# A change to a kernel

A Trainium2 kernel in raw Bass. Each change is traced through the code before it is run; then its result is given, and at the end why.

## The inputs

From the reference program:

~~~python
D_MODEL = 1024
BATCH = 1
SEQ = 512
DEPTH = 1
HEAD_DIM = 64
N_DIFF_HEADS = 4
DIFF_V_DIM = 2 * HEAD_DIM
N_SB_HEADS = 8
DIFF_QK_WIDTH = N_DIFF_HEADS * 2 * HEAD_DIM
DIFF_V_WIDTH = N_DIFF_HEADS * DIFF_V_DIM
SB_WIDTH = N_SB_HEADS * HEAD_DIM
MIX_WIDTH = DIFF_V_WIDTH + SB_WIDTH
QKV_WIDTH = 2 * DIFF_QK_WIDTH + DIFF_V_WIDTH + 3 * SB_WIDTH
QKV_SPLITS = (DIFF_QK_WIDTH, 2 * DIFF_QK_WIDTH, 2 * DIFF_QK_WIDTH + DIFF_V_WIDTH,
              2 * DIFF_QK_WIDTH + DIFF_V_WIDTH + SB_WIDTH,
              2 * DIFF_QK_WIDTH + DIFF_V_WIDTH + 2 * SB_WIDTH)
D_FF = 2816
CONV_WIDTH = 3
N_BUCKETS = 32
MAX_DISTANCE = 128
Q_BLOCK = 128
RMS_EPS = 1e-6
GRID_W = 64
CTX_LEN = 256
N_Q_HEADS = 8
N_KV_HEADS = 2
GROUP = N_Q_HEADS // N_KV_HEADS
WINDOW = 128
BLOCK = 128
ROPE_THETA = 10000.0
N_FOURIER_GROUPS = 4
FOURIER_GROUP_CH = 128
FOURIER_W = N_FOURIER_GROUPS * FOURIER_GROUP_CH
Q_W = N_Q_HEADS * HEAD_DIM
KV_W = N_KV_HEADS * HEAD_DIM
EPS = 1e-6
NEG = -1e30
def setup_inputs(seed=0):
    out = dict(first_inputs(seed))
    for name, value in second_inputs(seed + 1).items():
        if name != "x":
            out[name + "_2"] = value
    return out
def setup_inputs(seed=0):
    import zlib
    import numpy as np
    out = dict(_drawn_inputs(seed))
    spreads = {}
    factors = {'lambda_q1': 3.856,
     'lambda_k1': 2.799,
     'lambda_q2': 23.482,
     'conv_b': 6.78,
     'ctx_2': 3.563,
     'b_mod_2': 6.204,
     'g_pre1_2': 6.377,
     'g_post1_2': 6.934,
     'g_pre2_2': 4.413,
     'g_post2_2': 6.575,
     'sink_2': 8.0,
     'conv_b_2': 42.199}
    for name, (base, spread) in spreads.items():
        noise = np.random.default_rng([zlib.crc32(name.encode()), seed]).standard_normal(out[name].shape)
        drawn = base * np.exp(spread * noise) if base else spread * noise
        out[name] = __import__('jax').numpy.asarray(drawn.astype(out[name].dtype))
    for name, factor in factors.items():
        out[name] = (out[name] * factor).astype(out[name].dtype)
    return out
~~~

## The kernel

This version passes the check below. Parts that the changes do not touch are left out, as marked.

~~~python
import math
import numpy as np
import concourse.bass as bass
from concourse import mybir
T = 512
D = 1024
NF = 22
EPS = 1e-6
LAM_INIT = 0.2
NEG = -1e30
ZCAP = 320.0
SBNEG = -1e5
# ... lines 13 to 18 left out
COL = {}
# ... lines 20 to 24 left out
_CC = [("ident", 128), ("ones", 128), ("tri", 128), ("blk", 128), ("sbmask", 512), ("mlow", 128), ("mhigh", 128),
# ... lines 26 to 28 left out
for _n, _w in _CC:
# ... lines 30 to 39 stand in the diff
_at = 0
for _n, _w in _STREAM:
    CH[_n] = _at
    _at += _w
NCHUNK = _at
def build(nc, a, out):
    f32, f32r, bf16 = mybir.dt.float32, mybir.dt.float32r, mybir.dt.bfloat16
# ... lines 47 to 53 stand in the diff
    assert base <= nc.sbuf_usable_end, base
    def at(name, region, off, shape, dt=f32):
        return nc.alloc_sbuf_tensor_at(name, shape, dt, offset=R[region] + off).ap()
# ... lines 57 to 65 stand in the diff
    ones = at("ones", "K", kk + 512, [128, 128])
# ... lines 67 to 69 left out
    mrow = at("mrow", "K", kk + 2048, [4, 512])
# ... lines 71 to 77 left out
    def vc(name, i=0, n=1):
        lo = COL[name][0]
        return vec[:, lo + i:lo + i + n]
    epsc, onec = small[:, 0:1], small[:, 1:2]
# ... lines 82 to 88 stand in the diff
    amx, anm, asum, ask, atot, arc = (small[:, 192 + 4 * i:196 + 4 * i] for i in range(6))
    rtok = small[:, 216:220]
    nsink = small[:, 220:228]
    G_a, G_b, G_c, G_d, G_r, G_s = (at(n, "G", 2048 * i, [128, T])
                                    for i, n in enumerate(("G_a", "G_b", "G_c", "G_d", "G_r", "G_s")))
# ... lines 94 to 103 left out
    Z = [at(f"Z{i}", "G", 4096 * i, [128, 2, T]) for i in range(3)]
# ... lines 105 to 115 left out
    onesr = at("onesr", "M", 23040, [128, 128], f32r)
    sbr = at("sbr", "X", 11264, [128, T])
    sbt = at("sbt", "X", 13312, [128, T])
    BW = at("BW", "H", 0, [128, 4, 512])
    DL = [at(f"DL{i}", "H", 8192 + 4096 * i, [128, 2, 512]) for i in range(3)]
    DW = [at(f"DW{i}", "H", 20480 + 2048 * i, [128, 512]) for i in range(2)]
# ... lines 122 to 129 stand in the diff
          at("mw11", "A", 14336, [128, 4, 1024])]
    ACTV = at("ACTV", "A", 0, [128, NF, T])
    C = [at(f"C{i}", "M", 2048 * i, [128, T]) for i in range(4)]
    sacc = at("sacc", "M", 6144, [128, T])
    d_at = [("M", 8192), ("M", 12288), ("H", 0), ("H", 4096)]
# ... lines 135 to 168 left out
    PS = nc.alloc_psum_tensor("PS", [128, 8, T], f32).ap()
# ... lines 170 to 174 left out
    RS = {n: i + 1 for i, n in enumerate(("x", "p0", "s", "ctx", "p1", "n0", "p2", "n1", "p3"))}
    STAT = {n: i + 1 for i, n in enumerate(("x", "p0", "s", "p1", "p2", "p3"))}
    def source(i):
        name = [n for n, _ in _STREAM if CH[n] <= i][-1]
        n = i - CH[name]
# ... lines 180 to 216 stand in the diff
        return Hhi[:, k, 128 * tq:128 * tq + 128], Hlo[:, k, 128 * tq:128 * tq + 128]
    def mixt(k):
        return Mhi[:, k, :], Mlo[:, k, :]
    def products(e, o, lhs, rhs, first, last):
        e.matmul(o, lhs[0], rhs[0], start=first, stop=False)
# ... lines 222 to 228 stand in the diff
            last.then_inc(q["w_done"], 1)
        return last
    def group_product(e, i0, x, x_hi_lo):
        for k in range(8):
# ... lines 233 to 239 stand in the diff
    x_hi_lo_at = {"h_lo": 0}
# ... lines 241 to 254 left out
    def sync_program(e):
        ld = [0]
        def const(name, dst, lo, hi):
            e.dma_start(dst, a["consts"][:, lo:hi]).then_inc(q["l_ones" if name == "ones" else "l_masks"], 16)
# ... lines 259 to 261 left out
        e.dma_start(X[:, 0:2, :], a["x"][:, 0:2, :]).then_inc(q["l_x0"], 16)
        load_to(e, ld, 4)
        for i in range(1, 4):
            e.dma_start(X[:, 2 * i:2 * i + 2, :], a["x"][:, 2 * i:2 * i + 2, :]).then_inc(q[f"l_x{i}"], 16)
        load_to(e, ld, 5)
        const("ident", ident, *CCOL["ident"])
# ... lines 268 to 295 stand in the diff
                    ).then_inc(q["l_c2"], 16)
        e.dma_start(ccs, a["consts"][:, CCOL["cc"][0]:CCOL["sc"][1]]).then_inc(q["l_c2"], 16)
# ... lines 298 to 304 stand in the diff
        for c in range(8):
            e.wait_ge(q["x_new"], 24 + c + 1)
            e.dma_start(out[:, c, :], X[:, c, :]).then_inc(q["l_out"], 16)
        e.wait_ge(q["l_out"], 128)
        e.nop().then_inc(q["end"], 1)
    def tensor_program(e):
        def mod_group_part(g, ks, bank):
            for k in ks:
                last = e.matmul(PS[0:2, bank, :], csil[:, 2 * k:2 * k + 2],
                                mw[g][:, k // 2, 512 * (k % 2):512 * (k % 2) + 512], start=k == 0, stop=k == 7)
# ... lines 315 to 324 stand in the diff
        e.matmul(PS[:, 1, 0:2], ones, lprod, start=True, stop=True).then_inc(q["lam_mm"], 1)
        e.wait_ge(q["setup_act"], 2)
        group_product(e, CH["w_sq"], hx, "h_lo")
        e.wait_ge(q["x_acc"], 7)
        e.matmul(PS[:, 7, :], ones, G_s, start=True, stop=True).then_inc(q["stat"], 1)
# ... lines 330 to 332 left out
        for j in range(4):
# ... lines 334 to 339 left out
            chunk_product(e, CH["w_sk"] + j, hx, 4 + j % 2)
# ... lines 341 to 344 left out
            last = e.transpose(PS[:, 7, 128 * i:128 * i + 128], r1[:, 128 * i:128 * i + 128], ident)
# ... lines 346 to 352 stand in the diff
                        last = products(e, PS[:, banks[tq], :], hx_tok(k, tq), whalf(i0 + kc, j), k == 0, k == 7)
# ... lines 354 to 358 left out
        def sb_scores(s):
            j, kb, w = sb_geom(s)
            e.wait_ge(q["ks_ev"], j + 1)
            if s:
                e.wait_ge(q["sb_z"], s)
# ... lines 364 to 367 left out
            last.then_inc(q["sb_qk"], 1)
# ... lines 369 to 383 left out
        def sb_values(s):
# ... lines 385 to 391 left out
                                start=kb == 3, stop=kb == 0, skip_group_check=True)
# ... lines 393 to 398 stand in the diff
# ... lines 399 to 402 left out
        v_product(CH["w_dv"], [4, 5, 6, 7])
        e.wait_ge(q["const_hi"], 2)
        e.wait_ge(q["l_masks"], 64)
        for tick in range(18):
            if tick < 16:
# ... lines 408 to 411 left out
                if tick % 2 == 0:
                    if n >= 2:
                        e.wait_ge(q["qk_ev"], n - 1)
# ... lines 415 to 419 left out
            if tick >= 6 and tick % 4 == 2:
                if tick == 6:
                    e.wait_ge(q["vd"], 2)
# ... lines 423 to 428 stand in the diff
# ... lines 429 to 432 left out
            elif s == 0:
                e.wait_ge(q["sb_z"], 16)
                e.wait_ge(q["qk_ev"], 8)
# ... lines 436 to 448 left out
        def d_values(s):
            h, qb = s // 4, s % 4
            e.wait_ge(q["d_wt"], s + 1)
            if qb == 0:
                e.wait_ge(q["head_v"], 4 + h) if h else e.wait_ge(q["head_ln"], 4)
            for i in range(qb + 1):
# ... lines 455 to 522 stand in the diff
        for k in range(8):
            e.wait_ge(q["h_lo"], 8 + k + 1)
            if k == 7:
# ... lines 526 to 536 stand in the diff
            e.matmul(PS[:, 7, 0:256], ones, G_abcd[2 + c % 2][:, 0:256], start=c == 0,
# ... lines 538 to 544 stand in the diff
# ... lines 545 to 549 left out
# ... lines 550 to 556 stand in the diff
                    last = products(e, PS[:, o, :], wtile(i0 + f, o), (Dhi[f % 4], Dlo[f % 4]), f == 0, False)
                last.then_inc(q["w_done"], 1)
            for o in range(8):
# ... lines 560 to 566 stand in the diff
# ... lines 567 to 569 left out
        down(0, CH["w_down"], [(q["up_u"], 43), (q["up_u"], 44), (q["up_u"], 39), (q["up_u"], 40), (q["up_u"], 41),
# ... lines 571 to 576 left out
        def squares_sum(layer, c, bank, sq):
            e.wait_ge(q["sq_a"], 8 * layer + c + 1)
            e.matmul(PS[:, bank, :], ones, sq[c % 4], start=c == 0, stop=c == 7).then_inc(q["sq_mm"], 1)
        def hcx(k):
            return HChi[:, k, :], HClo[:, k, :]
        cK, cV = CH["w_kv2"], CH["w_kv2"] + 1
        e.wait_ge(q["p_y"], 13)
        for c in range(8):
            squares_sum(0, c, 3, sq_a)
            if c == 1:
                e.wait_ge(q["hc_lo"], 8)
# ... lines 588 to 594 stand in the diff
                last = products(e, PS[:, 5, 128 * tq:128 * tq + 128], x, wtile(cV, k), k == 0, k == 7)
# ... lines 596 to 608 stand in the diff
# ... lines 609 to 684 left out
        def a_values(s):
# ... lines 686 to 689 left out
            if s:
# ... lines 691 to 696 stand in the diff
# ... lines 697 to 707 left out
        for tick in range(37):
# ... lines 709 to 720 left out
        for n in range(16):
# ... lines 722 to 727 left out
# ... lines 728 to 734 stand in the diff
# ... lines 735 to 762 left out
        for o in range(8):
            if o == 0:
# ... lines 765 to 771 stand in the diff
                last = products(e, PS[:, o % 5, :], wtile(CH["w_out2"] + o, k), (MGhi[:, k, :], MGlo[:, k, :]),
# ... lines 773 to 777 left out
# ... lines 778 to 783 stand in the diff
        mod_columns(11, 2, 4)
        e.wait_ge(q["p_y"], 24)
        for k in range(8):
# ... lines 787 to 793 stand in the diff
        def up2_free(n):
# ... lines 795 to 801 stand in the diff
# ... lines 802 to 805 left out
    def scalar_program(e):
        hs = [0]
        def split_to(n):
            hi_to(e, hs, n)
        def act(o, i, func, sem, **kw):
            return e.activation(o, i, func, **kw).then_inc(q[sem], 1)
# ... lines 812 to 839 left out
        for tq in range(4):
            e.wait_ge(q["v_tq"], tq + 1) if tq < 3 else e.wait_ge(q["w_done"], CH["w_sv"] + 4)
# ... lines 842 to 845 left out
        def sb_logs(s):
            j, kb, w = sb_geom(s)
            lb, z, hi = lbuf(j, kb), Z[s % 3], lparts(j, kb)[0]
            e.wait_ge(q["sb_z"], s + 1)
# ... lines 850 to 863 left out
        def head_out(n, bank, r, v, done, count):
            e.wait_ge(q[done], count)
# ... lines 866 to 870 left out
        def head_norm(n, bank, r, v, dim):
            e.wait_ge(q["head_st"], n + 1)
            act(r, PS[:, bank, :], ACT.Ln, "head_ln", bias=epsc, scale=1.0 / dim)
            e.wait_ge(q["head_ln"], n + 1)
# ... lines 875 to 880 left out
        for tq in range(4):
            e.wait_ge(q["v_tq"], 3 + tq + 1) if tq < 3 else e.wait_ge(q["w_done"], CH["w_dv"] + 4)
            act(VD[:, tq, :], PS[:, 4 + tq, :], ACT.Identity, "vd", scale=rtok[:, tq:tq + 1])
        for tick in range(16):
# ... lines 885 to 902 left out
        def d_turned(s):
# ... lines 904 to 907 left out
# ... lines 908 to 932 stand in the diff
# ... lines 933 to 939 left out
        def post_chunk(layer, c, bank, done, count):
            e.wait_ge(q[done], count)
# ... lines 942 to 968 left out
        def prep_hi(layer, i0, f):
            e.wait_ge(q["up_act" if layer == 0 else "up2_act"], f + 1)
            if f >= 4:
                e.wait_ge(q["w_done"], i0 + f - 3)
            elif f >= 2:
                e.wait_ge(q["w_done"], i0)
# ... lines 975 to 977 left out
        def ctx_step(i):
# ... lines 979 to 987 left out
            elif i >= 10:
# ... lines 989 to 991 left out
                if c == 0:
                    e.wait_ge(q["gains"], 2)
# ... lines 994 to 1002 left out
        for n in range(2 * NF):
# ... lines 1004 to 1010 left out
            act(C[n % 4], G_abcd[n % 2], ACT.Identity, "up_m", bias=vc("cb", n // 2 + NF * (n % 2)),
                scale=vc("cw", 88 + n // 2 + NF * (n % 2)))
# ... lines 1013 to 1044 left out
        def normed(layer, bank, shift):
            rstd(G_r, bank, T, q["sq_mm"], 8 * layer + 8, f"n{layer}")
            for c in range(8):
                e.wait_ge(q["n_v"], 8 * layer + c + 1)
                if c == 0:
                    e.wait_ge(q["w_done"], CH["w_kv2"] if layer == 0 else CH["w_up2"])
# ... lines 1051 to 1063 left out
        for tq in range(4):
            e.wait_ge(q["v2_mm"], tq + 1) if tq < 3 else e.wait_ge(q["w_done"], CH["w_q2"] + 3)
            act(V2[:, tq, :], PS[:, 4 + tq % 2 * 3, 0:128], ACT.Copy, "v2_ev")
        split_to(CH["w_q2"] + 3 + AHEAD)
        e.wait_ge(q["w_done"], CH["w_f2"])
        act(Q2[:, 3, :], PS[:, 6, :], ACT.Copy, "qk2_ev")
        half = [0]
        def fill():
# ... lines 1072 to 1076 left out
            e.wait_ge(q["w_done"], CH["w_f2"] + n + 1)
# ... lines 1078 to 1107 left out
        def a_out(s):
# ... lines 1109 to 1116 left out
            act(AThi[:, j, cols], OT[r], ACT.Copy, "a_ohi")
        fill()
        fill()
        left = 38
# ... lines 1121 to 1127 stand in the diff
            while left > max(0, 38 - (tick + 1) * 38 // 34):
# ... lines 1129 to 1134 left out
        for n in range(16):
            e.wait_ge(q["ab_mm"], n + 1)
            if n == 0:
                e.wait_ge(q["w_done"], CH["w_dft"])
# ... lines 1139 to 1174 left out
        for n in range(2 * NF):
# ... lines 1176 to 1180 left out
            if n % 2 == 0:
                e.wait_ge(q["w_done"], CH["w_up2"] + n + 1)
                if f >= 4:
                    e.wait_ge(q["up2_act"], f - 3)
                act(C[f % 4], PS[:, n if n < 6 else n % 6, :], ACT.Identity, "up2_m", bias=vc("db", f),
                    scale=vc("dw", NF + f))
# ... lines 1187 to 1191 left out
    def vector_program(e):
        ls = [0]
        def split_to(n):
            lo_to(e, ls, n)
        def tt(o, x, y, op, sem):
            return e.tensor_tensor(o, x, y, op).then_inc(q[sem], 1)
        def ts(o, x, s1, s2, op0, op1, sem):
            return e.tensor_scalar(o, x, s1, s2, op0, op1).then_inc(q[sem], 1)
        def stt(o, x, s1, y, op0, op1, sem):
            return e.scalar_tensor_tensor(o, x, s1, y, op0, op1).then_inc(q[sem], 1)
# ... lines 1202 to 1206 left out
        e.wait_ge(q["setup_act"], 2)
# ... lines 1208 to 1222 left out
        for j in range(4):
            e.wait_ge(q["w_done"], CH["w_sq"] + j + 1)
            tt(QS[:, j, :], PS[:, j, :], r1, ALU.mult, "qs_ev")
        for j in range(4):
            split_to(CH["w_sk"] + j + AHEAD)
            e.wait_ge(q["w_done"], CH["w_sk"] + j + 1)
# ... lines 1229 to 1232 left out
        def sb_logits(s):
            j, kb, w = sb_geom(s)
            e.wait_ge(q["sb_qk"], s + 1)
# ... lines 1236 to 1241 left out
        def sb_log_lo(s):
            j, kb, w = sb_geom(s)
            hi, lo = lparts(j, kb)
            e.wait_ge(q["sb_e"], 3 * s + 3)
            tt(lo, lbuf(j, kb), hi.bitcast(f32), ALU.subtract, "sb_lo")
        def sb_exponents(s):
            z = Z[s % 3][:, :, 0:sb_geom(s)[2]]
            e.wait_ge(q["sb_tri"], s + 1)
            stt(z, z, 0.125, PS[:, 2:4, 0:sb_geom(s)[2]], ALU.mult, ALU.subtract, "sb_a")
        def head_norm(n, r, v, gain):
            m = 4 + n if n < 4 else n - 4
            e.wait_ge(q["head_r"], n + 1)
# ... lines 1254 to 1259 stand in the diff
        for tick in range(16):
            if tick:
                sb_logits(tick)
            if tick % 2:
                n = tick // 2
                split_to(CH["w_dq"] + n + AHEAD)
                e.wait_ge(q["w_done"], CH["w_dq"] + n + 1)
# ... lines 1267 to 1275 stand in the diff
            e.wait_ge(q["d_qk"], s + 1)
            if s == 0:
                e.wait_ge(q["l_brow"], 32)
            stt(l[:, :, 0:n], PS[:, b:b + 2, 0:n], 0.125, BW[:, h:h + 1, 512 - n:512].to_broadcast([128, 2, n]),
                ALU.mult, ALU.add, "d_l")
            e.wait_ge(q["d_l"], s + 1)
            e.tensor_reduce(dmx[:, s % 4, :], l[:, :, 0:n], AX.X, ALU.max, negate=True).then_inc(q["d_mx"], 1)
        def d_weights(s):
# ... lines 1284 to 1288 left out
            tt(drl[:, g, 0:1], drs[:, g, 1:2], lamc, ALU.mult, "d_ch")
            e.wait_ge(q["d_ch"], 3 * s + 2)
            if s >= 2:
                e.wait_ge(q["d_tr"], s - 1)
# ... lines 1293 to 1325 stand in the diff
                e.wait_ge(q["p_acc"], 7 * layer + c - 1)
            tt(G_s, G_s, G_abcd[c % 2], ALU.add, "p_acc")
        def residual(layer, c, gains):
# ... lines 1329 to 1338 left out
            stt(X[:, c, :], v, gains[:, c:c + 1], X[:, c, :], ALU.mult, ALU.add, "x_new")
        for o in range(8):
# ... lines 1341 to 1346 stand in the diff
                e.wait_ge(q["mg_mm"], 1)
            stt(Hlo[:, c, :], X[:, c, :], vc("g_pre2", c), Hhi[:, c, :].bitcast(f32), ALU.mult, ALU.subtract, "h_lo")
        e.wait_ge(q["l_xback"], 16)
        residual(0, 0, vc("g_post1", n=8))
        residual(0, 1, vc("g_post1", n=8))
        scaled_lo(0)
        for k in range(1, 8):
# ... lines 1354 to 1360 stand in the diff
            tt(Dlo[f % 4], ACTV[:, f, :], Dhi[f % 4].bitcast(f32), ALU.subtract, "dd_lo")
# ... lines 1362 to 1374 left out
        for n in range(2 * NF):
# ... lines 1376 to 1379 left out
            e.wait_ge(q["w_done"], CH["w_up"] + n + 1)
# ... lines 1381 to 1386 left out
        def down(layer, i0):
# ... lines 1388 to 1392 left out
            split_to(i0 + NF - 2 + AHEAD)
            for o in range(1, 8):
                post_sum(1 if layer == 0 else 3, o)
        down(0, CH["w_down"])
        for c in range(8):
# ... lines 1398 to 1404 stand in the diff
                if c < 8:
                    if c >= 2:
                        e.wait_ge(q["n_lo"], 8 * layer + c - 1)
                    elif c == 0:
                        e.wait_ge(q["x_new"], 8 * layer + 16)
                        e.wait_ge(q["gains"], 2 if layer == 0 else 4)
                    stt(G_abcd[c % 2], X[:, c, :], gains[:, c:c + 1], G_r, ALU.mult, ALU.mult, "n_v")
                if c:
                    e.wait_ge(q["n_hi"], 8 * layer + c)
# ... lines 1414 to 1421 stand in the diff
        ts(identb, ident, 1.0, 1.0, ALU.mult, ALU.mult, "bm_cc")
# ... lines 1423 to 1449 left out
        def a_stats(s):
# ... lines 1451 to 1454 left out
            e.tensor_reduce(amx[:, i:i + 1], flat[:, 0:n], AX.X, ALU.max, negate=True).then_inc(q["a_st"], 1)
# ... lines 1456 to 1480 left out
        for tick in range(37):
            if tick == 6:
                e.wait_ge(q["const_hi"], 3)
                tt(cclo, ccs, cchi.bitcast(f32), ALU.subtract, "bm_cc")
            if tick < 32:
                a_stats(tick)
# ... lines 1487 to 1496 stand in the diff
                e.wait_ge(q["w_done"], CH["w_dft"])
            tt(ABlo[:, n // 4, n % 4, :], PS[:, n % 4, 0:256], ABhi[:, n // 4, n % 4, :].bitcast(f32), ALU.subtract,
               "ab_lo")
        split_to(CH["w_dft"] + AHEAD)
# ... lines 1501 to 1525 left out
        for o in range(8):
            split_to(CH["w_out2"] + o + AHEAD)
            if o:
                post_sum(2, o)
        for c in range(8):
# ... lines 1531 to 1540 stand in the diff
            src, dst = PS[:, n % 6, :], C[f % 4]
            if n % 2 == 0:
                e.wait_ge(q["up2_m"], f + 1)
                stt(dst[:, 1:T], src[:, 0:T - 1], vc("dw", f), dst[:, 1:T], ALU.mult, ALU.add, "up2_c")
                e.wait_ge(q["up2_c"], n + 1)
                stt(dst[:, 0:T - 1], src[:, 1:T], vc("dw", 2 * NF + f), dst[:, 0:T - 1], ALU.mult, ALU.add, "up2_c")
            else:
                e.wait_ge(q["up2_s"], f + 1)
                e.wait_ge(q["w_done"], CH["w_up2"] + n + 1)
# ... lines 1550 to 1560 left out
        e.wait_ge(q["gains"], 5)
        for c in range(8):
            residual(3, c, P2)
    def gpsimd_program(e):
        for c in range(1, 8):
            e.wait_ge(q["x_sq"], c + 1)
# ... lines 1567 to 1576 stand in the diff
                e.wait_ge(q["s_acc"], c - 1)
            e.tensor_tensor(sacc, sacc, G_abcd[2 + c % 2], ALU.add).then_inc(q["s_acc"], 1)
        for c in range(8):
# ... lines 1580 to 1585 left out
            if c:
                e.wait_ge(q["hc_hi"], c)
                w = G_abcd[2 + (c - 1) % 2][:, 0:256]
                e.tensor_tensor(HClo[:, c - 1, :], w, HChi[:, c - 1, :].bitcast(f32),
                                ALU.subtract).then_inc(q["hc_lo"], 1)
        e.wait_ge(q["hc_hi"], 8)
        e.tensor_tensor(HClo[:, 7, :], G_abcd[3][:, 0:256], HChi[:, 7, :].bitcast(f32),
                        ALU.subtract).then_inc(q["hc_lo"], 1)
# ... lines 1594 to 1600 left out
    with nc.Block() as block:
        @block.sync
        def _(e):
            sync_program(e)
        @block.scalar
        def _(e):
            scalar_program(e)
        @block.vector
        def _(e):
            vector_program(e)
        @block.gpsimd
        def _(e):
            gpsimd_program(e)
        @block.tensor
        def _(e):
# ... lines 1616 to 1660 left out
def kernel(**inputs):
# ... lines 1662 to 1678 left out
    def put(name, v):
        lo, hi = COL[name]
# ... lines 1681 to 1731 left out
~~~

## The check

Each version is built for the chip and then run in the instruction-level simulator with its race detector on. The run must end, and the outputs must be finite and agree with the reference within bounds. A version can fail by a data race, a semaphore race, a deadlock, NaN or inf, wrong values, a read of memory that it has not written, or a refusal by the build. The simulator fills memory that was never written with NaN and refuses most reads of bytes that still belong to an earlier tile. The race detector takes semaphore waits and drains, with what follows from them, as order. Queue order serves between TensorE's matmuls and transposes, except in the row-tile case below; on another engine it does not order a compute instruction's write after an earlier compute instruction's read, whatever the distance. It also counts as data races, when nothing orders them, two engines on one PSUM bank and 32-partition quadrant, reads included; two matmuls from different row tiles of one tiling mode into one bank and quadrant; and two Pool instructions in which different Q7 cores both read or both write the same 16 partitions, the cores being counted from each operand's start partition. A wait on an engine's compute instruction covers its earlier compute instructions. Most reads of SBUF or PSUM bytes last written under another tensor's name are refused, padding included.

## Change 1, to the kernel above

~~~diff
--- before.py
+++ after.py
@@ -30,10 +30,10 @@
     CCOL[_n] = (_at, _at + _w)
     _at += _w
 NC = _at
-NR = NH = 5
+NS = 5
 AHEAD = 5
-MOD_STREAMED = 9
-_STREAM = [("w_sq", 4), ("w_sk", 4), ("w_sv", 4), ("w_dv", 4), ("w_dq", 4), ("w_dk", 4), ("w_mod", 36), ("w_o", 8),
+MOD_SUMS = 9
+_STREAM = [("w_sq", 4), ("w_sk", 4), ("w_sv", 4), ("w_dv", 4), ("w_dq", 4), ("w_dk", 4), ("w_o", 8),
            ("w_up", 44), ("w_down", 22), ("w_kv2", 2), ("w_q2", 4), ("w_f2", 4), ("w_g2", 16), ("w_dft", 4),
            ("w_p", 8), ("w_out2", 8), ("w_up2", 44), ("w_down2", 22)]
 CH = {}
@@ -47,7 +47,7 @@
     ALU, ACT, AX = mybir.AluOpType, mybir.ActivationFunctionType, mybir.AxisListType
     base = (nc.sbuf_base + 31) // 32 * 32
     R = {}
-    for name, size in [("H", 32768), ("A", 49152), ("M", 32768), ("X", 16384), ("RAW", 20480), ("HL", 40960),
+    for name, size in [("H", 32768), ("A", 49152), ("M", 32768), ("X", 16384), ("W", 40960), ("P", 12288),
                        ("G", 12288), ("K", 7744)]:
         R[name] = base
         base += size
@@ -57,9 +57,11 @@
     Hhi = at("Hhi", "H", 0, [128, 8, T], f32r)
     Hlo = at("Hlo", "H", 16384, [128, 8, T], f32r)
     X = at("X", "X", 0, [128, 8, T])
-    raw = [at(f"raw{i}", "RAW", 4096 * i, [128, 1024]) for i in range(NR)]
-    whi = [at(f"whi{i}", "HL", 8192 * i, [128, 1024], f32r) for i in range(NH)]
-    wlo = [at(f"wlo{i}", "HL", 8192 * i + 4096, [128, 1024], f32r) for i in range(NH)]
+    raw = [at(f"raw{i}", "W", 8192 * i, [128, 1024]) for i in range(NS)]
+    wlo = [at(f"wlo{i}", "W", 8192 * i, [128, 1024], f32r) for i in range(NS)]
+    whi = [at(f"whi{i}", "W", 8192 * i + 4096, [128, 1024], f32r) for i in range(NS)]
+    wm = [at(f"wm{i}", "P", 4096 * i, [128, 2, 512]) for i in range(2)]
+    macc = at("macc", "P", 8192, [128, 2, 512])
     vec = at("vec", "K", 0, [128, NV])
     kk = (NV * 4 + 31) // 32 * 32
     ident = at("ident", "K", kk, [128, 128])
@@ -82,7 +84,6 @@
     lamc, gd = small[:, 2:3], small[:, 3:4]
     lprod, lexp = small[:, 4:6], small[:, 6:8]
     csil = small[:, 8:24]
-    csil2 = csil.rearrange("p (k e) -> p k e", e=2)
     MOD = small[:, 24:120].rearrange("p (j e) -> p j e", e=2)
     G1, G1c, P1, G2, P2 = (small[:, 120 + 8 * i:128 + 8 * i] for i in range(5))
     dmx, dsum, drs, drl = (small[:, 160 + 8 * i:168 + 8 * i].rearrange("p (s e) -> p s e", e=2) for i in range(4))
@@ -122,8 +123,6 @@
     DT = [at(f"DT{i}", "H", 24576 + 2048 * i, [128, 512]) for i in range(2)]
     dnr = at("dnr", "H", 28672, [128, T])
     dnv = at("dnv", "H", 30720, [128, T])
-    cx = at("cx", "A", 0, [128, 160], f32r)
-    cx4 = cx[:, 0:32].rearrange("p (k e) -> p k e", e=4)
     Y_A = at("Y_A", "A", 0, [128, 8, T])
     Y_M = at("Y_M", "M", 0, [128, 8, T])
     mw = [at("mw9", "H", 16384, [128, 4, 1024]), at("mw10", "H", 16384, [128, 4, 1024]),
@@ -180,37 +179,41 @@
         if name == "w_p":
             return a["w_pf" if n % 2 else "w_pa"][n // 2]
         return a[name][n]
-    POOL_LO = set(range(CH["w_mod"] + 2, CH["w_o"], 2))
-    N_POOL_LO = [len([c for c in POOL_LO if c <= i]) for i in range(NCHUNK)]
-    def lo_event(i):
-        return (q["w_lo_pool"], N_POOL_LO[i]) if i in POOL_LO else (q["w_lo"], i + 1 - N_POOL_LO[i])
     def load_to(e, state, n):
         while state[0] < min(n, NCHUNK):
             i = state[0]
-            if i >= NR:
-                e.wait_ge(*lo_event(i - NR))
-            e.dma_start(raw[i % NR], source(i)).then_inc(q[f"raw{i % NR}"], 16)
+            if i >= NS:
+                e.wait_ge(q["w_done"], i - NS + 1)
+            e.dma_start(raw[i % NS], source(i)).then_inc(q[f"raw{i % NS}"], 16)
             state[0] += 1
     def hi_to(e, state, n):
         while state[0] < min(n, NCHUNK):
             i = state[0]
-            e.wait_ge(q[f"raw{i % NR}"], 16 * (i // NR + 1))
-            if i >= NH:
-                e.wait_ge(q["w_done"], i - NH + 1)
-            e.activation(whi[i % NH], raw[i % NR], ACT.Copy).then_inc(q["w_hi"], 1)
+            e.wait_ge(q[f"raw{i % NS}"], 16 * (i // NS + 1))
+            e.activation(whi[i % NS], raw[i % NS], ACT.Copy).then_inc(q["w_hi"], 1)
             state[0] += 1
     def lo_to(e, state, n):
         while state[0] < min(n, NCHUNK):
             i = state[0]
-            if i not in POOL_LO:
-                e.wait_ge(q["w_hi"], i + 1)
-                e.tensor_tensor(wlo[i % NH], raw[i % NR], whi[i % NH].bitcast(f32),
-                                ALU.subtract).then_inc(q["w_lo"], 1)
+            e.wait_ge(q["w_hi"], i + 1)
+            e.tensor_tensor(wlo[i % NS], raw[i % NS], whi[i % NS].bitcast(f32), ALU.subtract).then_inc(q["w_lo"], 1)
             state[0] += 1
+    def mod_vectors(g):
+        return 2 if g < 4 else 1
+    MOD_OPS = [0]
+    for n in range(4 * MOD_SUMS):
+        MOD_OPS.append(MOD_OPS[-1] + 2 * mod_vectors(n // 4))
+    MOD_NTH = {g: n + 1 for n, g in enumerate((0, 1, 2, 3, 9, 10, 4, 5, 6, 7, 8, 11))}
+    MOD_STEP = {2: 4, 8: 5, 14: 6, 20: 7, 26: 8}
+    MROW_NTH = {9: 1, 10: 2, 11: 3}
+    def mod_load(e, n):
+        if n >= 2:
+            e.wait_ge(q["mod_acc"], MOD_OPS[n - 1])
+        e.dma_start(wm[n % 2], a["w_mod"][n].rearrange("p (j c) -> p j c", j=2)).then_inc(q[f"wm{n % 2}"], 16)
     def wtile(i, k):
-        return whi[i % NH][:, 128 * k:128 * k + 128], wlo[i % NH][:, 128 * k:128 * k + 128]
+        return whi[i % NS][:, 128 * k:128 * k + 128], wlo[i % NS][:, 128 * k:128 * k + 128]
     def whalf(i, j):
-        return whi[i % NH][:, 512 * j:512 * j + 512], wlo[i % NH][:, 512 * j:512 * j + 512]
+        return whi[i % NS][:, 512 * j:512 * j + 512], wlo[i % NS][:, 512 * j:512 * j + 512]
     def hx(k):
         return Hhi[:, k, :], Hlo[:, k, :]
     def hx_tok(k, tq):
@@ -222,7 +225,7 @@
         e.matmul(o, lhs[0], rhs[1], start=False, stop=False)
         return e.matmul(o, lhs[1], rhs[0], start=False, stop=last)
     def chunk_product(e, i, x, bank, ks=range(8), done=True, off=0, nk=8, width=T):
-        e.wait_ge(*lo_event(i))
+        e.wait_ge(q["w_lo"], i + 1)
         for k in ks:
             last = products(e, PS[:, bank, 0:width], wtile(i, off + k), x(k), k == 0, k == nk - 1)
         if done and ks[-1] == nk - 1:
@@ -233,7 +236,7 @@
             e.wait_ge(q[x_hi_lo], x_hi_lo_at[x_hi_lo] + k + 1)
             for j in range(4):
                 if k == 0:
-                    e.wait_ge(*lo_event(i0 + j))
+                    e.wait_ge(q["w_lo"], i0 + j + 1)
                 last = products(e, PS[:, j, :], wtile(i0 + j, k), x(k), k == 0, k == 7)
                 if k == 7:
                     last.then_inc(q["w_done"], 1)
@@ -268,28 +271,35 @@
         const("tri", tri, *CCOL["tri"])
         const("blk", blk, *CCOL["blk"])
         const("sbmask", sbmask, *CCOL["sbmask"])
-        load_to(e, ld, 16)
+        load_to(e, ld, 8)
+        mod_load(e, 0)
+        mod_load(e, 1)
+        load_to(e, ld, 12)
         e.wait_ge(q["brow"], 8)
         e.dma_start(a["scratch"], brow).then_inc(q["l_brow"], 16)
-        load_to(e, ld, CH["w_mod"] + 9)
+        for n in range(2, 10):
+            load_to(e, ld, 20 + n)
+            mod_load(e, n)
+        load_to(e, ld, CH["w_o"] + NS)
         e.wait_ge(q["l_brow"], 16)
-        e.wait_ge(q["w_done"], CH["w_mod"])
+        e.wait_ge(q["w_done"], CH["w_o"])
         win = bass.AP(tensor=a["scratch"].tensor, offset=127, ap=[[4 * 640 - 1, 128], [640, 4], [1, 512]])
         e.dma_start(BW, win).then_inc(q["l_brow"], 16)
-        load_to(e, ld, CH["w_o"] + 9)
         e.wait_ge(q["mix"], 8)
         e.wait_ge(q["d_tr"], 16)
-        e.wait_ge(q["mcol"], 9)
         e.dma_start(X, a["x"]).then_inc(q["l_xback"], 16)
         e.wait_ge(q["d_pv"], 16)
         e.dma_start(mw[0], a["w_mod"][36:40].rearrange("c p n -> p c n")).then_inc(q["l_mw"], 16)
-        load_to(e, ld, CH["w_up"] + 9)
+        for n in range(10, 16):
+            load_to(e, ld, CH["w_o"] + NS + n - 9)
+            mod_load(e, n)
+        load_to(e, ld, CH["w_up"] + NS)
         e.wait_ge(q["w_done"], CH["w_up"])
         e.dma_start(Xc, a["ctx"]).then_inc(q["l_xback"], 16)
-        load_to(e, ld, CH["w_down"] + 9)
+        load_to(e, ld, CH["w_down"] + NS)
         e.wait_ge(q["w_done"], CH["w_down"])
         e.dma_start(mw[1], a["w_mod"][40:44].rearrange("c p n -> p c n")).then_inc(q["l_mw"], 16)
-        load_to(e, ld, CH["w_q2"] + 7)
+        load_to(e, ld, CH["w_q2"] + 4)
         e.wait_ge(q["kvc_mm"], 2)
         e.dma_start(permc, a["consts"][:, CCOL["perm"][0]:CCOL["perm"][1]]).then_inc(q["l_c2"], 16)
         e.dma_start(bmf, a["consts"][:, CCOL["mlow"][0]:CCOL["mhigh"][1]].rearrange("p (a b) -> p a b", a=2)
@@ -298,7 +308,10 @@
         e.wait_ge(q["n_lo"], 8)
         e.dma_start(ropeC, a["rope"][:, 0, :]).then_inc(q["l_rope"], 16)
         e.dma_start(ropeS, a["rope"][:, 1, :]).then_inc(q["l_rope"], 16)
-        load_to(e, ld, CH["w_out2"] + 9)
+        for n, at in zip(range(16, 36), (1, 1, 5, 5, 6, 6, 8, 8, 9, 9, 11, 12, 12, 13, 14, 15, 16, 16, 18, 18)):
+            load_to(e, ld, CH["w_f2"] + at)
+            mod_load(e, n)
+        load_to(e, ld, CH["w_out2"] + NS)
         e.wait_ge(q["w_done"], CH["w_out2"])
         e.dma_start(mw[2], a["w_mod"][44:48].rearrange("c p n -> p c n")).then_inc(q["l_mw"], 16)
         load_to(e, ld, NCHUNK)
@@ -315,10 +328,17 @@
             if ks[-1] == 7:
                 last.then_inc(q["mg_mm"], 1)
         def mod_columns(g, rows, bank):
-            e.wait_ge(q["mrow"], g + 1)
+            e.wait_ge(q["mrow"], MROW_NTH[g])
             for n in range(4):
                 last = e.matmul(PS[:, bank, 2 * n:2 * n + 2], mrow[0:rows, 128 * n:128 * n + 128],
                                 vec[0:rows, COL["sel"][0]:COL["sel"][1]], start=True, stop=True)
+            last.then_inc(q["mcol"], 1)
+        def acc_columns(g, bank, at):
+            e.wait_ge(q["mod_acc"], MOD_OPS[4 * g + 4])
+            for n in range(4):
+                for v in range(mod_vectors(g)):
+                    last = e.matmul(PS[:, bank, at + 2 * n + v:at + 2 * n + v + 1], macc[:, v, 128 * n:128 * n + 128],
+                                    ones[:, 0:1], start=True, stop=True)
             last.then_inc(q["mcol"], 1)
         e.wait_ge(q["l_ones"], 16)
         e.wait_ge(q["setup"], 4)
@@ -346,7 +366,7 @@
         last.then_inc(q["brow_mm"], 1)
         def v_product(i0, banks):
             for kc in range(4):
-                e.wait_ge(*lo_event(i0 + kc))
+                e.wait_ge(q["w_lo"], i0 + kc + 1)
                 for j in range(2):
                     k = 2 * kc + j
                     for tq in range(4):
@@ -393,6 +413,9 @@
             last.then_inc(q["sb_av"], 1)
         def head_stat(n, weight, r, bank):
             e.wait_ge(q["head_q"], n + 1)
+            if bank == 5:
+                if n:
+                    e.wait_ge(q["mod"], (0, 1, 1, 2)[n])
             if n:
                 e.wait_ge(q["head_ln"], n)
             e.matmul(PS[:, bank, :], weight, r, start=True, stop=True).then_inc(q["head_st"], 1)
@@ -423,6 +446,9 @@
                 head_stat(tick // 4 - 1, blk, sbr, 5)
             if tick >= 2:
                 sb_values(tick - 2)
+            if tick == 8:
+                e.wait_ge(q["head_ln"], 1)
+                acc_columns(0, 5, 0)
             if tick:
                 sb_sums(tick - 1)
         def d_scores(s):
@@ -455,68 +481,47 @@
                 last = e.matmul(PS[:, 5, 128 * qb:128 * qb + 128], VD[:, i, 128 * h:128 * h + 128],
                                 DT[s % 2][:, 128 * i:128 * i + 128], start=i == 0, stop=i == qb)
             last.then_inc(q["d_pv"], 1)
-        def mod_chunk(n):
-            g, i = n // 4, n % 4
-            c = CH["w_mod"] + n
-            e.wait_ge(*lo_event(c))
-            if i == 0 and g:
-                e.wait_ge(q["mrow"], g)
-            for j in range(2):
-                k = 2 * i + j
-                w = cx[:, 4 * k:4 * k + 128]
-                hi, lo = whalf(c, j)
-                e.matmul(PS[:, 6, :], w, hi, start=k == 0, stop=False)
-                last = e.matmul(PS[:, 6, :], w, lo, start=False, stop=k == 7)
-            last.then_inc(q["w_done"], 1)
-            if i == 1 and g:
-                columns_7(g - 1)
-        def columns_7(g):
-            e.wait_ge(q["mod"], g) if g else e.wait_ge(q["qk_ev"], 8)
-            if g in (3, 5, 7, 8):
-                e.wait_ge(q["head_ln"], {3: 5, 5: 6, 7: 7, 8: 8}[g])
-            mod_columns(g, 4, 7)
         for tick in range(20):
             if tick == 0:
                 sb_values(14)
+                e.wait_ge(q["head_ln"], 3)
+                acc_columns(1, 5, 0)
                 sb_sums(15)
             if tick == 1:
                 sb_values(15)
             if tick < 16:
                 d_scores(tick)
-            for n in (2 * tick, 2 * tick + 1):
-                if n == 0:
-                    e.wait_ge(q["cx"], 3)
-                if n < 4 * MOD_STREAMED:
-                    mod_chunk(n)
             if 2 <= tick < 18:
                 d_turn(tick - 2)
             if tick == 1:
                 head_stat(3, blk, sbr, 5)
             if tick in (7, 11, 15, 19):
-                e.wait_ge(q["mod"], {7: 3, 11: 5, 15: 7, 19: 8}[tick])
                 head_stat(2 + (tick + 1) // 4, ones, dnr, 7)
             if 3 <= tick < 19:
                 d_values(tick - 3)
-        columns_7(8)
         for o in range(8):
             b = o % 5
             if o < 5:
                 e.wait_ge(*[(q["d_l"], 15), (q["d_l"], 15), (q["d_l"], 16), (q["d_l"], 16), (q["d_wt"], 16)][o])
             else:
                 e.wait_ge(q["p_y"], o - 4)
-            e.wait_ge(*lo_event(CH["w_o"] + o))
+            e.wait_ge(q["w_lo"], CH["w_o"] + o + 1)
             for i, k in enumerate((4, 5, 6, 7, 0, 1, 2, 3)):
                 if o == 0:
                     e.wait_ge(q["mix"], i + 1)
                 last = products(e, PS[:, b, :], wtile(CH["w_o"] + o, k), mixt(k), i == 0, i == 7)
             last.then_inc(q["w_done"], 1)
+            if o == 4:
+                acc_columns(2, 6, 0)
         def post_stat(layer, bank):
             e.wait_ge(q["p_acc"], 7 * (layer + 1))
             e.matmul(PS[:, bank, :], ones, G_s, start=True, stop=True).then_inc(q["stat"], 1)
         e.wait_ge(q["head_v"], 8)
         e.wait_ge(q["l_mw"], 16)
         mod_group_part(0, range(0, 2), 5)
-        e.wait_ge(q["mod"], 9)
+        e.wait_ge(q["mod"], MOD_NTH[2])
+        acc_columns(3, 6, 0)
+        e.wait_ge(q["head_ln"], 8)
         post_stat(0, 7)
         mod_group_part(0, range(2, 8), 5)
         e.wait_ge(q["p_y"], 8)
@@ -526,11 +531,12 @@
                 mod_columns(9, 2, 4)
             for j in range(4):
                 if k == 0:
-                    e.wait_ge(*lo_event(CH["w_up"] + j))
+                    e.wait_ge(q["w_lo"], CH["w_up"] + j + 1)
                 last = products(e, PS[:, j, :], wtile(CH["w_up"] + j, k), hx(k), k == 0, k == 7)
                 if k == 7:
                     last.then_inc(q["w_done"], 1)
         e.wait_ge(q["s_acc"], 7)
+        e.wait_ge(q["mod"], MOD_NTH[3])
         e.matmul(PS[:, 6, :], ones, sacc, start=True, stop=True).then_inc(q["stat"], 1)
         def ctx_sum(c):
             e.wait_ge(q["ctx_sq"], c + 1)
@@ -538,7 +544,7 @@
                      stop=c == 7).then_inc(q["ctx_mm"], 1)
         for n in range(4, 2 * NF):
             if n == 4:
-                e.wait_ge(q["mod"], 10)
+                e.wait_ge(q["mod"], MOD_NTH[9])
             elif n >= 6:
                 e.wait_ge(q["up_u"], n - 5)
             chunk_product(e, CH["w_up"] + n, hx, n % 6)
@@ -550,7 +556,7 @@
         def down(layer, i0, bank_free):
             for f in range(NF - 2):
                 e.wait_ge(q["dd_lo"], NF * layer + f + 1)
-                e.wait_ge(*lo_event(i0 + f))
+                e.wait_ge(q["w_lo"], i0 + f + 1)
                 for o in (6, 7, 2, 3, 4, 5, 0, 1):
                     if f == 0:
                         e.wait_ge(*bank_free[o])
@@ -560,7 +566,7 @@
                 for f in (NF - 2, NF - 1):
                     if o == 0:
                         e.wait_ge(q["dd_lo"], NF * layer + f + 1)
-                        e.wait_ge(*lo_event(i0 + f))
+                        e.wait_ge(q["w_lo"], i0 + f + 1)
                     last = products(e, PS[:, o, :], wtile(i0 + f, o), (Dhi[f % 4], Dlo[f % 4]), False, f == NF - 1)
                     if o == 7:
                         last.then_inc(q["w_done"], 1)
@@ -588,7 +594,7 @@
                 chunk_product(e, cK, hcx, 4, done=False, width=256).then_inc(q["kvc_mm"], 1)
         e.wait_ge(q["p_y"], 14)
         mod_columns(10, 2, 2)
-        e.wait_ge(*lo_event(cV))
+        e.wait_ge(q["w_lo"], cV + 1)
         for tq in range(2):
             for k in range(8):
                 x = (HChi[:, k, 128 * tq:128 * tq + 128], HClo[:, k, 128 * tq:128 * tq + 128])
@@ -596,13 +602,13 @@
         last.then_inc(q["kvc_mm"], 1)
         cs = [cK, CH["w_q2"], CH["w_q2"] + 1, CH["w_q2"] + 2]
         e.wait_ge(q["r_ln"], RS["p1"])
-        e.wait_ge(q["mrow"], 11)
-        e.wait_ge(q["mod"], 11)
+        e.wait_ge(q["mrow"], MROW_NTH[10])
+        e.wait_ge(q["mod"], MOD_NTH[10])
         for k in range(8):
             e.wait_ge(q["n_lo"], k + 1)
             for j, c in enumerate(cs):
                 if k == 0:
-                    e.wait_ge(*lo_event(c))
+                    e.wait_ge(q["w_lo"], c + 1)
                 last = products(e, PS[:, j, :], wtile(c, k), hx(k), k == 0, k == 7)
                 if k == 7:
                     last.then_inc(q["q2_mm"] if j else q["w_done"], 1)
@@ -691,6 +697,10 @@
                 e.wait_ge(q["a_o"], s)
             if s >= 4:
                 e.wait_ge(q["a_ot"], (s - 2) // 2)
+            if s in MOD_STEP:
+                acc_columns(MOD_STEP[s], 6, 256)
+            elif s - 1 in MOD_STEP:
+                e.wait_ge(q["mod"], MOD_NTH[MOD_STEP[s - 1]])
             for i in range(n):
                 v = V2[:, k0 + i, 64 * h:64 * h + 64] if i < nl else VC[:, i - nl, 64 * h:64 * h + 64]
                 last = e.matmul(o, PT2[s % 2][:, 128 * i:128 * i + 128], v, start=i == 0, stop=i == n - 1)
@@ -728,7 +738,7 @@
             products(e, PS[:, n % 4, 0:256], (Fhi[:, g, 128 * st:128 * st + 128], Flo[:, g, 128 * st:128 * st + 128]),
                      (cchi, cclo), True, True).then_inc(q["ab_mm"], 1)
         for c in range(4):
-            e.wait_ge(*lo_event(CH["w_dft"] + c))
+            e.wait_ge(q["w_lo"], CH["w_dft"] + c + 1)
         for g in range(4):
             if g < 2:
                 e.wait_ge(q["a_pt"], 32)
@@ -765,7 +775,7 @@
                 e.wait_ge(q["mg_ab"], 16)
             if o >= 5:
                 e.wait_ge(q["p_y"], 16 + o - 4)
-            e.wait_ge(*lo_event(CH["w_out2"] + o))
+            e.wait_ge(q["w_lo"], CH["w_out2"] + o + 1)
             for k in range(8):
                 if o == 0:
                     e.wait_ge(q["mg_lo"], k + 1)
@@ -778,6 +788,7 @@
         post_stat(2, 7)
         mod_group_part(2, range(2, 8), 5)
         e.wait_ge(q["a_ot"], 16)
+        e.wait_ge(q["mod"], MOD_NTH[8])
         for c in range(8):
             squares_sum(1, c, 6, sq_b)
         e.wait_ge(q["p_y"], 21)
@@ -787,7 +798,7 @@
             e.wait_ge(q["n_lo"], 8 + k + 1)
             for j in range(4):
                 if k == 0:
-                    e.wait_ge(*lo_event(CH["w_up2"] + j))
+                    e.wait_ge(q["w_lo"], CH["w_up2"] + j + 1)
                 last = products(e, PS[:, j, :], wtile(CH["w_up2"] + j, k), hx(k), k == 0, k == 7)
                 if k == 7:
                     last.then_inc(q["w_done"], 1)
@@ -795,7 +806,7 @@
             return (q["up2_act"], n // 2 + 1) if n % 2 else (q["up2_c"], n + 2)
         for n in range(4, 2 * NF):
             if n == 4:
-                e.wait_ge(q["mod"], 12)
+                e.wait_ge(q["mod"], MOD_NTH[11])
             elif n >= 6:
                 e.wait_ge(*up2_free(n - 6))
             chunk_product(e, CH["w_up2"] + n, hx, n % 6)
@@ -908,25 +919,15 @@
             act(DT[s % 2][:, 0:n], PS[:, 4, 0:n], ACT.Copy, "d_wt")
         def mod_row(g, rows, bank, done, count):
             e.wait_ge(q[done], count)
-            if g:
-                e.wait_ge(q["mcol"], g)
+            if g > 9:
+                e.wait_ge(q["mcol"], MOD_NTH[g - 1])
             act(mrow[0:rows, :], PS[0:rows, bank, :], ACT.Copy, "mrow")
         for tick in range(20):
             if tick == 0:
                 sb_weights(15)
-                e.wait_ge(q["sb_qk"], 16)
-                e.wait_ge(q["setup_act"], 1)
-                act(cx[:, 32:160], ones, ACT.Copy, "cx", scale=0.0)
-                act(cx4[:, :, 0:2], csil2, ACT.Copy, "cx")
+                split_to(CH["w_o"] + 4)
             if tick == 1:
                 head_out(3, 4, sbr, sbt, "sb_av", 16)
-            for n in (2 * tick, 2 * tick + 1):
-                if n < 4 * MOD_STREAMED:
-                    split_to(min(CH["w_mod"] + n + AHEAD, CH["w_o"] + 4))
-                    if n % 4 == 3:
-                        if n == 3:
-                            e.wait_ge(q["sb_z"], 16)
-                        mod_row(n // 4, 4, 6, "w_done", CH["w_mod"] + n + 1)
             if tick < 16:
                 d_exps(tick)
             if 2 <= tick < 18:
@@ -1121,7 +1122,7 @@
         for tick in range(37):
             if tick == 6:
                 e.wait_ge(q["l_c2"], 48)
-                e.wait_ge(q["mcol"], 11)
+                e.wait_ge(q["mcol"], MOD_NTH[10])
                 act(cchi, ccs, ACT.Copy, "const_hi")
             if tick < 32:
                 a_exps(tick)
@@ -1254,6 +1255,30 @@
             stt(v, v, gain, r, ALU.mult, ALU.mult, "head_n")
             e.wait_ge(q["mix_hi"], n + 1)
             tt(Mlo[:, m, :], v, Mhi[:, m, :].bitcast(f32), ALU.subtract, "mix")
+        mods = [0, 0]
+        def mod_part(count):
+            for _ in range(count):
+                n, i = mods
+                nv = mod_vectors(n // 4)
+                j, v = i // nv, i % nv
+                k = 2 * (n % 4) + j
+                c, x, o = csil[:, 2 * k + v:2 * k + v + 1], wm[n % 2][:, j, :], macc[:, v, :]
+                if i == 0:
+                    e.wait_ge(q[f"wm{n % 2}"], 16 * (n // 2 + 1))
+                if k:
+                    e.wait_ge(q["mod_acc"], MOD_OPS[n] + i - nv + 1)
+                    stt(o, x, c, o, ALU.mult, ALU.add, "mod_acc")
+                else:
+                    e.wait_ge(q["setup_act"], 1)
+                    if n >= 4:
+                        e.wait_ge(q["mcol"], MOD_NTH[n // 4 - 1])
+                    ts(o, x, c, 1.0, ALU.mult, ALU.mult, "mod_acc")
+                mods[:] = [n, i + 1] if i + 1 < 2 * nv else [n + 1, 0]
+        def mod_add(g, bank, at):
+            v = mod_vectors(g)
+            e.wait_ge(q["mcol"], MOD_NTH[g])
+            tt(MOD[:, 4 * g:4 * g + 4, 0:v], PS[:, bank, at:at + 8].rearrange("p (j e) -> p j e", e=2)[:, :, 0:v],
+               vc("bmod", 4 * g, n=4).unsqueeze(2).to_broadcast([128, 4, v]), ALU.add, "mod")
         sb_logits(0)
         sb_log_lo(0)
         split_to(CH["w_dv"] + 4 + AHEAD - 1)
@@ -1267,9 +1292,12 @@
                 tt((QD if n < 4 else KD)[:, n % 4, :], PS[:, 6 + n % 2, :], r1, ALU.mult, "qk_ev")
             if tick >= 6 and tick % 4 == 2:
                 head_norm(tick // 4 - 1, sbr, sbt, vc("sbn"))
+            if tick == 8:
+                mod_add(0, 5, 0)
             if tick:
                 sb_exponents(tick - 1)
                 sb_log_lo(tick)
+            mod_part(2)
         def d_logits(s):
             h, qb = s // 4, s % 4
             n, b, l = 128 * (qb + 1), 2 * (s % 2), DL[s % 3]
@@ -1293,33 +1321,19 @@
             ts(w[:, 0:n], l[:, 1, 0:n], drl[:, g, 0:1], 1.0, ALU.mult, ALU.mult, "d_ch")
             e.wait_ge(q["d_ch"], 3 * s + 3)
             stt(w[:, 0:n], l[:, 0, 0:n], drs[:, g, 0:1], w[:, 0:n], ALU.mult, ALU.subtract, "d_w")
-        def mod_add(g, bank):
-            e.wait_ge(q["mcol"], g + 1)
-            tt(MOD[:, 4 * g:4 * g + 4, :], PS[:, bank, 0:8].rearrange("p (j e) -> p j e", e=2),
-               vc("bmod", 4 * g, n=4).unsqueeze(2).to_broadcast([128, 4, 2]), ALU.add, "mod")
         for tick in range(20):
             if tick == 0:
                 sb_exponents(15)
-                e.wait_ge(q["cx"], 2)
-                tt(cx4[:, :, 2:4], csil2, cx4[:, :, 0:2].bitcast(f32), ALU.subtract, "cx")
+                split_to(CH["w_o"] + 4)
+                mod_add(1, 5, 0)
             if 1 <= tick < 17:
                 d_weights(tick - 1)
             if tick < 16:
                 d_logits(tick)
-            for n in (2 * tick, 2 * tick + 1):
-                if n < 4 * MOD_STREAMED:
-                    split_to(min(CH["w_mod"] + n + AHEAD, CH["w_o"] + 4))
-                    if n % 4 == 1 and n > 4:
-                        mod_add(n // 4 - 1, 7)
             if tick == 1:
                 head_norm(3, sbr, sbt, vc("sbn"))
             if tick in (7, 11, 15, 19):
                 head_norm(2 + (tick + 1) // 4, dnr, dnv, gd)
-        mod_add(8, 7)
-        e.wait_ge(q["mod"], 9)
-        stt(G1, MOD[:, 8:16, 0], 1.0, vc("h_pre1", n=8), ALU.add, ALU.mult, "gains")
-        stt(G1c, MOD[:, 8:16, 1], 1.0, vc("h_pre1", n=8), ALU.add, ALU.mult, "gains")
-        tt(P1, MOD[:, 16:24, 0], vc("h_post1", n=8), ALU.mult, "gains")
         def post_sum(layer, c):
             e.wait_ge(q["p_sq"], 8 * layer + c + 1)
             if c > 1:
@@ -1341,6 +1355,9 @@
             split_to(CH["w_o"] + o + AHEAD)
             if o:
                 post_sum(0, o)
+            if o == 4:
+                mod_add(2, 6, 0)
+            mod_part(4)
         def scaled_lo(c):
             e.wait_ge(q["h_hi"], 8 + c + 1)
             if c == 0:
@@ -1354,7 +1371,11 @@
             if k < 7:
                 residual(0, k + 1, vc("g_post1", n=8))
             scaled_lo(k)
-        mod_add(9, 4)
+        mod_add(3, 6, 0)
+        e.wait_ge(q["mod"], MOD_NTH[3])
+        stt(G1, MOD[:, 8:16, 0], 1.0, vc("h_pre1", n=8), ALU.add, ALU.mult, "gains")
+        stt(G1c, MOD[:, 8:16, 1], 1.0, vc("h_pre1", n=8), ALU.add, ALU.mult, "gains")
+        mod_add(9, 4, 0)
         split_to(CH["w_up"] + 4 + AHEAD - 1)
         def prep_lo(layer, f):
             e.wait_ge(q["dd_hi"], NF * layer + f + 1)
@@ -1398,7 +1419,7 @@
             residual(1, c, vc("g_post2", n=8))
             if c == 7:
                 split_to(CH["w_q2"] + 3)
-        mod_add(10, 2)
+        mod_add(10, 2, 0)
         def normed(layer, gains, shift):
             e.wait_ge(q["r"], RS[f"n{layer}"])
             for c in range(9):
@@ -1414,8 +1435,6 @@
                     stt(Hlo[:, c - 1, :], G_abcd[(c - 1) % 2], shift(c - 1), Hhi[:, c - 1, :].bitcast(f32), ALU.add,
                         ALU.subtract, "n_lo")
         normed(0, G1, lambda c: MOD[:, c, 0:1])
-        e.wait_ge(q["mod"], 11)
-        stt(G2, MOD[:, 32:40, 0], 1.0, vc("h_pre2", n=8), ALU.add, ALU.mult, "gains")
         e.wait_ge(q["l_c2"], 48)
         ts(mlowb, bmf[:, 0, :], 1.0, 1.0, ALU.mult, ALU.mult, "bm_cc")
         ts(mhighb, bmf[:, 1, :], 1.0, 1.0, ALU.mult, ALU.mult, "bm_cc")
@@ -1487,10 +1506,17 @@
             while left > max(0, 38 - (tick + 1) * 38 // 34):
                 left -= 1
                 fill()
+            if tick % 6 < 4 and tick < 30:
+                mod_part(2)
             if 3 <= tick < 35:
                 a_scaled(tick - 3)
+                if tick - 3 in MOD_STEP:
+                    mod_add(MOD_STEP[tick - 3], 6, 256)
             if tick >= 5 and (tick - 5) % 2:
                 a_out_lo(tick - 5)
+        e.wait_ge(q["mod"], MOD_NTH[8])
+        tt(P1, MOD[:, 16:24, 0], vc("h_post1", n=8), ALU.mult, "gains")
+        stt(G2, MOD[:, 32:40, 0], 1.0, vc("h_pre2", n=8), ALU.add, ALU.mult, "gains")
         for n in range(16):
             e.wait_ge(q["ab_hi"], n + 1)
             if n == 0:
@@ -1531,10 +1557,10 @@
             residual(2, c, P1)
             if c == 1:
                 pass
-        mod_add(11, 4)
+        mod_add(11, 4, 0)
         split_to(CH["w_up2"] + 4)
         normed(1, G2, lambda c: MOD[:, 24 + c, 0:1])
-        e.wait_ge(q["mod"], 12)
+        e.wait_ge(q["mod"], MOD_NTH[11])
         tt(P2, MOD[:, 40:48, 0], vc("h_post2", n=8), ALU.mult, "gains")
         def up2_second(n):
             f = n // 2
@@ -1567,10 +1593,6 @@
             if c > 1:
                 e.wait_ge(q["x_acc"], c - 1)
             e.tensor_tensor(G_s, G_s, G_abcd[c % 4], ALU.add).then_inc(q["x_acc"], 1)
-        for i in sorted(POOL_LO):
-            e.wait_ge(q["w_hi"], i + 1)
-            e.tensor_tensor(wlo[i % NH], raw[i % NR], whi[i % NH].bitcast(f32),
-                            ALU.subtract).then_inc(q["w_lo_pool"], 1)
         for c in range(1, 8):
             e.wait_ge(q["s_sq"], c + 1)
             if c > 1:
~~~

### Trace

1. Diff order.
- Constants: `NS = 5`, `w_mod` leaves `_STREAM`. New indices: w_dq 16, w_o 24, w_up 32, w_down 76, w_kv2 98, w_q2 100, w_f2 104, w_out2 136, NCHUNK 210.
- Layout: regions W and P; `wlo` takes `raw`'s bytes; `wm`, `macc` new; `cx` gone.
- Helpers: loads wait on `w_done`; Pool low halves gone; `mod_load` on semaphores wm0 and wm1.
- Sync: chunk loads interleaved with 36 modulation loads; `mcol` 9 wait removed.
- Tensor: `acc_columns` on banks 5 and 6; `head_stat` guard; `mod_chunk` gone.
- Scalar: `cx` and rows 0 to 8 gone.
- Vector: `mod_part`, new `mod_add`, gains moved.
- Pool: low-half loop gone.

2. Space. The old RAW+HL held 61440 bytes; W+P hold 53248. The total falls by 8192. Five slots of 8192 fill W, and `macc` ends P at 12288.

3. Does `wlo` over `raw` race? The activation reads `raw`, then `e.wait_ge(q["w_hi"], i + 1)` precedes the subtraction in place. The next DMA waits `w_done` i-4, which follows the matmuls of that slot. The next `whi` write waits for that DMA, so its old readers are done too. Each name is written before it is read. Closed.

4. Arithmetic of `mod_part`. For n=0 the operations are (j0,v0), (j0,v1), (j1,v0), (j1,v1), counts 1 to 4. At i=2 the wait is 0+2-2+1=1, the first write of `macc` v0. At n=1, i=0 it is 4+0-2+1=3, the last v0 write. With one vector (n=17, i=0) it is 66, the previous operation. Restart at n=4 waits `mcol` 1 and at n=16 waits `mcol` 4, so the tensor reads of `macc` are over. `csil[:, 2k+v]` and column half j match the layout used by `mod_group_part`. The matmul with `ones[:, 0:1]` sums partitions into column 2n+v. `mod_add` reads only 0:v, so no unwritten column is read. Operands are SBUF, partition 0, fp32 with a [P,1] scalar, hence legal.

5. First stage. Sixteen ticks of two operations give chunks 0 to 7. Chunk 2 at tick 4 needs `load_to(22)`, whose last load waits `w_done` 17; vector tick 1 has waited for 17 already. Chunk 7 at tick 14 needs `load_to(27)`, `w_done` 22, and tick 13 waited for 23. In reverse, the split at tick 15 reaches chunk 27, loaded by `load_to(28)` after `mod_load(7)`, which needs count 24, reached at tick 11. `load_to(12)` before `brow` covers chunk 11, the last that `w_sk` splitting asks for; code producing `brow` is left out.

6. Bank 5. At tick 8 `acc_columns(0, 5, 0)` waits `head_ln` 1 and `mod_acc` 16, complete at vector tick 7. `head_stat` 1 and 2 wait `mod` 1. At the next loop's tick 0, group 1 waits `head_ln` 3 and count 32, finished before vector `sb_exponents(15)`. That matters because `sb_sums(15)` follows on tensor: vector does not need it to reach 32. `head_stat` 3 waits `mod` 2. `d_values` follows `head_ln` 4. No collision, no cycle.

7. What did the removed `mcol` 9 wait protect? It implied the last `d_values`. The remaining `mix` 8 implies the eighth head's output, evacuated after the last `d_pv`, so order remains. Bank 7 loses its `mod` waits, but the tensor waits `qk_ev` 8 at s=0, and `post_stat(0, 7)` gains `head_ln` 8.

8. w_o. Eight iterations of four operations consume chunks 8 to 15. At o=4 the tensor waits 48, finished at vector o=3; vector `mod_add(2, 6, 0)` then gets `mcol` 3. Chunk 15 at o=7 needs `load_to(35)`, `w_done` 30, i.e. o=5. Split at o=6 wants chunk 34, in that same load, behind `mod_load(14)` needing 52, reached at o=4. Group 3 waits `mod` 3 and 64; the `sacc` matmul on bank 6 waits `mod` 4. Closed.

9. Counting orders. Tensor signals groups 0,1,2,3,9,10,4,...,8,11, and `MOD_NTH` gives the same ranks. `mrow` has three writes, ranks 1 to 3; `mod_row` for 10 and 11 waits ranks 5 and 6. `gains` goes G1, G1c, P1, G2, P2, so waits of 2, 4 and 5 still name the right writes. G1 uses groups 2,3; P1 4,5; G2 8,9; all covered.

10. Down to q2. Tail chunks 98 to 102 fit five slots with `w_done` 98. `load_to(104)` needs `w_done` 99, from the grouped product, which depends on `n_lo`, not on the constants loaded afterwards. No cycle there.

11. Attention. Twenty ticks of two operations consume chunks 16 to 35: ticks 0-3, 6-9, 12-15, 18-21, 24-27. Groups end at ticks 3, 9, 15, 21, 27; `mod_add` comes at ticks 5, 11, 17, 23, 29, before each restart. Last load: `at` 18 needs `w_done` 117, i.e. 26 half-chunks; 32 are scheduled before tick 27.

12. Can a split outrun the loads? `mod_load(19)` waits 68, reached by vector tick 1 after its fills. By then four half-chunks have been filled, index 1. If splitting ran AHEAD=5 past it, chunk 109 would sit behind this wait, a cycle. If it ran four ahead, chunk 108 suffices, and `at`=5 loads it. The same test at later places gives 6 for load 21, 9 for 25, 14 for 30, 18 for 35, exactly the printed numbers. The vector `fill` is left out; the table agrees exactly with the four-ahead version.

13. Bank 6 at column 256. After `acc_columns`, `a_values(s)` runs; the next one waits `mod`. The `a_ot` wait at s=4 for one pair places a pair's transposes after `a_values(3)`, so nothing of another engine should touch the bank while vector reads it. The exact columns of `o` are left out.

14. Weighing. No printed line yields a fault. The riskiest new access is the `acc_columns` write into bank 6 during attention, closed by `e.wait_ge(q["mod"], MOD_NTH[MOD_STEP[s - 1]])` together with the `a_o` and `a_ot` waits. The remaining doubt is a deadlock between `load_to` and `mod_load` through the unseen fill or `brow` code. The forecast is a pass.

Verdict before the run: it passes the check (chance of passing: 75 in 100).

### Result

The version deadlocked.

~~~text
DeadlockException: Deadlock detected!
simulate(): machine quiescent with 18 timeline(s) still parked — deadlock:
  core 0 I-1828: parked on SemWait { wait: SyncWait { sync_type: semaphore, id: 111, ant_name: Some("raw4"), wait_mode: sem_ge_imm, wait_value: Some(352), wait_reg: None }, receive_overhead_ns: 8 }
  core 0 I-4188: parked on SemWait { wait: SyncWait { sync_type: semaphore, id: 135, ant_name: Some("w_hi"), wait_mode: sem_ge_imm, wait_value: Some(110), wait_reg: None }, receive_overhead_ns: 7 }
  core 0 I-481: parked on SemWait { wait: SyncWait { sync_type: semaphore, id: 118, ant_name: Some("mod_acc"), wait_mode: sem_ge_imm, wait_value: Some(68), wait_reg: None }, receive_overhead_ns: 0 }
  core 0 I-5454: parked on SemWait { wait: SyncWait { sync_type: semaphore, id: 140, ant_name: Some("r"), wait_mode: sem_ge_imm, wait_value: Some(7), wait_reg: None }, receive_overhead_ns: 35 }
[cut]
~~~

## Trying a fix

The message, cut after four timelines, shows `raw4` 352, the load of chunk 109, and `w_hi` 110, its split; `mod_acc` 68 belongs to `mod_load(19)`, behind `load_to(109)`, which stops at chunk 108. `r` 7 is `RS["p2"]`, a later stage. Before attention `mod_acc` is 64; tick 0 makes it 66, and tick 1's `fill()` precedes the `mod_part(2)` giving 68. That fourth half-chunk likely calls `split_to(CH["w_f2"] + 1 + AHEAD)`, hence 110. Step 12 named this cycle but dismissed it. The new `at` tuple set it off. Before each `mod_load` from load 18 on, one repair is to load every chunk split up to the awaited tick: `at` = completed half-chunk pairs + 4. Entries for loads 21, 23 to 26, 28, 30, 31, 33 and 35 are also one short.

~~~diff
--- before.py
+++ after.py
@@ -309,5 +309,5 @@
         e.dma_start(ropeC, a["rope"][:, 0, :]).then_inc(q["l_rope"], 16)
         e.dma_start(ropeS, a["rope"][:, 1, :]).then_inc(q["l_rope"], 16)
-        for n, at in zip(range(16, 36), (1, 1, 5, 5, 6, 6, 8, 8, 9, 9, 11, 12, 12, 13, 14, 15, 16, 16, 18, 18)):
+        for n, at in zip(range(16, 36), (1, 1, 5, 6, 6, 7, 8, 9, 10, 10, 12, 12, 13, 13, 15, 16, 16, 17, 18, 19)):
             load_to(e, ld, CH["w_f2"] + at)
             mod_load(e, n)
~~~

With 6 at load 19, chunk 109 waits only `w_done` 105, which the two fills before tick 0 should supply; the other entries follow the same count. Each raised load waits for a chunk the fills have already finished, so no opposite cycle should appear. The left-out `fill` might split elsewhere, and attention's bank 6 accesses have not yet been exercised beyond the first ticks. A pass is more likely than not. Chance of passing: 68 in 100.

The patched version passed the check.

The run bears out the load table as the fault. It agrees with the guess about `fill`, whose body is not printed. The patch cures: each chunk split before an awaited `mod_acc` count is now loaded ahead of that wait, with no order added beyond moved loads and no part of the change given up. The raised entries other than load 19's were not run singly, and the patched version was not run on a chip.

## Why change 1 failed

The deciding rule is in the code: each engine's program runs in order, so a load placed behind a wait cannot start until that wait is met. Before the change, 36 chunks of `w_mod` were part of `_STREAM`. `load_to` then took every streamed chunk in the order of that list, and the loader had no second stream's `mod_acc` wait to stand behind. A chip would hang as well; the hang page of the Trainium skill lists an unsatisfiable set of semaphore waits as a cause.

The trace in hindsight. Step 12 wrote the true condition, "If splitting ran AHEAD=5 past it, chunk 109 would sit behind this wait, a cycle", and then dropped it because "the table agrees exactly with the four-ahead version". That took the new table as proof of its own premise. Nor is the agreement exact: counted the trace's way, loads 18 and 20 (three and five half-chunks) give 4 and 5, where the table has 5 and 6.

The printed code pointed the other way: `AHEAD = 5`, `split_to(CH["w_dq"] + n + AHEAD)`, `split_to(CH["w_out2"] + o + AHEAD)`, and scalar's `split_to(CH["w_q2"] + 3 + AHEAD)`, which already reaches chunk 107 before the first fill. One more chunk per filled chunk gives 108 for chunk 104 and 109 for chunk 105.

Step 14 named this deadlock as the remaining doubt, yet forecast a pass. Its "No printed line yields a fault" is false: the printed tuple gives load 19 an `at` of 5, one short. The recounted totals in steps 4, 8 and 11 hold.

To carry over. Where one queue interleaves two load streams, take for each blocking wait the furthest chunk the consumer splits before it makes the awaited increment, using the kernel's own look-ahead constant. Check that this chunk's load stands ahead of the wait; do not infer the look-ahead from the new table.
